# A change to a kernel

A Trainium2 kernel in raw Bass for eight cores. Each change is traced through the code before it is run; then its result is given, and at the end why.

## The inputs

From the reference program:

~~~python
D_MODEL = 1024
BATCH = 8
SEQ = 8192
DEPTH = 1
HG_HEADS = 4
HG_DK = 128
HG_DV = 128
HG_WIDTH = HG_HEADS * HG_DK
HG_VWIDTH = HG_HEADS * HG_DV
HG_CHUNK = 32
ATT_HEADS = 8
ATT_KV_HEADS = 2
ATT_GROUP = ATT_HEADS // ATT_KV_HEADS
ATT_HD = 64
ATT_WIDTH = ATT_HEADS * ATT_HD
ATT_KV_WIDTH = ATT_KV_HEADS * ATT_HD
WINDOW = 128
D_FF = 2816
CONV_W = 3
EPS = 1e-6
HG_Q0 = 0
HG_F0 = HG_Q0 + HG_WIDTH
HG_I0 = HG_F0 + HG_WIDTH
HG_G0 = HG_I0 + HG_VWIDTH
AT_Q0 = HG_G0 + HG_VWIDTH
AT_K0 = AT_Q0 + ATT_WIDTH
AT_V0 = AT_K0 + ATT_KV_WIDTH
GATE_A0 = AT_V0 + ATT_KV_WIDTH
GATE_B0 = GATE_A0 + D_MODEL
IN_COLS = GATE_B0 + D_MODEL
kernel_name = "hgrn2_swa_sink_gated_hybrid"
def setup_inputs(seed: int = 0) -> dict:
    key = jax.random.key(seed)
    ks = jax.random.split(key, 16)
    nrm = lambda k, shape, fan_in: jax.random.normal(k, shape, jnp.float32) * fan_in ** -0.5
    return {
        "x": jax.random.normal(ks[0], (BATCH, SEQ, D_MODEL), jnp.float32),
        "norm1_g": 1.0 + 0.02 * jax.random.normal(ks[1], (DEPTH, D_MODEL), jnp.float32),
        "w_in": nrm(ks[2], (DEPTH, D_MODEL, IN_COLS), D_MODEL),
        "hgrn_lb_logits": 0.1 * jax.random.normal(ks[3], (DEPTH + 1, HG_WIDTH), jnp.float32),
        "hgrn_out_g": 1.0 + 0.02 * jax.random.normal(ks[4], (DEPTH, HG_DV), jnp.float32),
        "q_norm_g": 1.0 + 0.02 * jax.random.normal(ks[5], (DEPTH, ATT_HD), jnp.float32),
        "k_norm_g": 1.0 + 0.02 * jax.random.normal(ks[6], (DEPTH, ATT_HD), jnp.float32),
        "attn_sinks": 0.5 * jax.random.normal(ks[7], (DEPTH, ATT_HEADS), jnp.float32),
        "w_branch_a": nrm(ks[8], (DEPTH, HG_VWIDTH, D_MODEL), HG_VWIDTH),
        "w_branch_b": nrm(ks[9], (DEPTH, ATT_WIDTH, D_MODEL), ATT_WIDTH),
        "w_out": nrm(ks[10], (DEPTH, D_MODEL, D_MODEL), D_MODEL),
        "norm2_g": 1.0 + 0.02 * jax.random.normal(ks[11], (DEPTH, D_MODEL), jnp.float32),
        "w_up": nrm(ks[12], (DEPTH, D_MODEL, 2 * D_FF), D_MODEL),
        "conv_w": nrm(ks[13], (DEPTH, CONV_W, D_FF), CONV_W),
        "conv_b": 0.02 * jax.random.normal(ks[14], (DEPTH, D_FF), jnp.float32),
        "w_down": nrm(ks[15], (DEPTH, D_FF, D_MODEL), D_FF),
    }
~~~

## The kernel

This version passes the check below. Parts that the changes do not touch are left out, as marked.

~~~python
from contextlib import ExitStack
import numpy as np
import ml_dtypes
import concourse.bass as bass
import concourse.mybir as mybir
from concourse.bass_utils import run_bass_kernel_spmd
F32 = mybir.dt.float32
BF16 = mybir.dt.bfloat16
AF = mybir.ActivationFunctionType
ALU = mybir.AluOpType
AX = mybir.AxisListType
N_CORES = 8
D = 1024
SEQ = 8192
T = 512
NB = T // 128
DFF = 2816
NFC = DFF // 128
EPS = 1e-6
MM = 0.2158
LEAD, SLACK, X1_FROM, XR_AT = 20.0, 10.0, 17, 3
DUE = ((0.0, 0.0), (0.2, 0.0), (2.4, 0.667), (3.2, 1.0))
HOLD, PATIENCE = 5.0, 0.8
BIAS_FIRST = -20.0
NORM_AT, MLP_AT, F_AFTER = (3, 4, 5, 6), (16, 18, 20, 21), ("aq", 2, 0)
BIAS = dict(w=-5.0, kt=-3.0, ot=-6.0, hT=-3.0, h2T=-3.0, ws=3.0, ys=3.0, x1s=1.0, sT=-1.0, osq=-1.0, eexp=-0.5, Rb=-0.5, sadd=-0.5, sdec=-0.5)
N_XT, N_W, N_XS, N_FA, N_BA, N_EF = 8, 9, 4, 8, 16, 3
CAP_A, CAP_F, CAP_FIRST = 5, 4, 8
DN_FROM = 34
HG_Q0, HG_F0, HG_I0, HG_G0, AT_Q0, AT_K0, GA0, GB0 = 0, 512, 1024, 1536, 2048, 2560, 2816, 3840
def _host_consts():
    c = {}
    bf = ml_dtypes.bfloat16
    c["ident"] = np.eye(128, dtype=np.float32).astype(bf)
    s = np.arange(128)[:, None]
    t = np.arange(128)[None, :]
    c["mask_st"] = (s <= t).astype(np.float32)
    blk = np.zeros((128, 128), dtype=np.float32)
    blk[:64, :64] = 1.0
    blk[64:, 64:] = 1.0
    c["blk64"] = blk.astype(bf)
    sm = np.ones((128, T), dtype=np.float32)
    sm[:, 0::128] = 0.0
    c["scanmask"] = sm.astype(bf)
    dm = np.zeros((128, 2, 2, 4, 128), dtype=np.float64)
    for kv in range(2):
        for g in range(4):
            hh = kv * 4 + g
            slope = 2.0 ** (-8.0 * (hh + 1) / 8.0)
            d_cur = (t - s).astype(np.float64)
            d_prev = d_cur + 128.0
            dm[:, kv, 1, g, :] = np.where(d_cur >= 0, -slope * d_cur, -30000.0)
            dm[:, kv, 0, g, :] = np.where(d_prev < 128, -slope * d_prev, -30000.0)
    c["dm"] = dm.astype(np.float32).astype(bf)
    return c
def _pieces():
    ps = []
    def add(kind, name, loads, perm=None):
        ps.append(dict(kind=kind, name=name, loads=loads, perm=perm))
    for nm, c0 in (("f", HG_F0), ("q", HG_Q0)):
        for j in range(2):
            add("A", (nm, j), [("w_in", 0, c0 + j * 256, 8, 0, 256)])
    for j in range(2):
        add("A", ("aq", j), [("w_in", 0, AT_Q0 + j * 128, 8, 0, 128), ("w_in", 0, AT_Q0 + 256 + j * 128, 8, 128, 128)], "q")
    add("A", ("akv", 0), [("w_in", 0, AT_K0, 8, 0, 256)])
    for j in range(2):
        add("A", ("i", j), [("w_in", j * 512, HG_I0, 4, 0, 512)])
    for j in range(2):
        add("A", ("g", j), [("w_in", 0, HG_G0 + j * 256, 8, 0, 256)])
    for j in range(8):
        add("A", ("gab", j), [("w_in", 0, GA0 + j * 128, 8, 0, 128), ("w_in", 0, GB0 + j * 128, 8, 128, 128)])
    for j in range(4):
        add("A", ("wab", j), [("w_a", 0, j * 256, 4, 0, 256), ("w_b", 0, j * 256, 4, 0, 256)])
    for hf in range(2):
        for j in range(2):
            add("A", ("wo", hf * 2 + j), [("w_out", j * 512, hf * 512, 4, 0, 512)])
# ... lines 77 to 105 left out
CF = dict(g1=(0, 8), g2=(8, 8), lbl=(16, 8), og=(24, 1), qg=(25, 1), kg=(26, 1), sink=(27, 4), gqrow=(32, 64), gkrow=(96, 64),
          cw=(160, 66), cb=(226, 22))
CFN = 248
CB = dict(ident=(0, 128), blk64=(128, 128), scan=(256, 512))
CBN = 768
class Ring:
    def __init__(self, n):
        self.free = [(i, None) for i in range(n)]
        self.slot = {}
        self.before = {}
        self.asking = []
    def take(self, key):
        i, held = self.free.pop(0)
        self.slot[key] = i
        self.before[key] = held
    def give(self, key):
        self.free.append((self.slot[key], key))
class Plan:
    LONG = dict(nsq=1.04, fsq=1.04, trc=.48, f_tanh=.48, q_tanh=.48, g_tanh=.48, ga_tanh=.48, gb_tanh=.48, lg=.52, exn=.52, exp=.52,
# ... lines 125 to 130 left out
    MOVE = dict(xn=1.65, xm=1.65, xr=1.65, x1=1.65, x1s=1.65, ys=1.65, hT=1.9, h2T=1.9, kt=1.0, ot=1.0, w=1.65, ws=1.65, wc=3.7)
    TABLES = dict(f_tanh=(0, 2), q_tanh=(0, 2), g_tanh=(0, 2), ga_tanh=(0, 2), gb_tanh=(0, 2), gelu=(2,), lg=(1,), aqln=(1,), rdln=(1,),
                  exn=(0, 1), exp=(0, 1), gdec=(0, 1), aqexp=(0, 1), eexp=(0, 1), rdexp=(0, 1))
    def __init__(self, ntile):
# ... lines 135 to 144 left out
        self.xs = Ring(N_XS)
        self.xt = Ring(N_XT)
        self.w = Ring(N_W)
        self.held = {"A": 0, "F": 0}
# ... lines 149 to 152 left out
    def later(self, when, what, *args):
        self.events.append((when, self.tick, what, args))
        self.tick += 1
        i = len(self.events) - 1
        while i and self.events[(i - 1) // 2] > self.events[i]:
            j = (i - 1) // 2
            self.events[i], self.events[j] = self.events[j], self.events[i]
            i = j
# ... lines 161 to 174 left out
    def go(self, chain):
        for ask in chain:
            kind = ask[0]
            if kind == "done":
                if ask[1] in self.fin:
                    continue
                self.await_.setdefault(ask[1], []).append(chain)
            elif kind == "slots":
                ring, keys = ask[1], ask[2:]
                if not ring.asking and len(ring.free) >= len(keys):
                    for k in keys:
                        ring.take(k)
                    continue
                ring.asking.append((keys, chain))
            elif kind == "room":
                self.queueing[ask[1]] = chain
            elif kind == "at":
                self.later(max(self.now, ask[1]), "go", chain)
            else:
                eng, key = ask
                self.queue[eng].append((self.now + (BIAS_FIRST if key[0] == "xn" and key[1] < 2 else BIAS.get(key[0], 0.0)), self.tick, key, chain, self.now))
                self.tick += 1
                self.idle.add(eng)
            return
    def give(self, ring, key):
        if ring is self.fa and ring.slot[key] >= N_FA and ("g", 1, 0) in self.end:
            return
        ring.give(key)
        if ring is self.fa and ("g", 1, 0) in self.end:
            ring.free = [f for f in ring.free if f[0] < N_FA]
        while ring.asking and len(ring.free) >= len(ring.asking[0][0]):
            keys, chain = ring.asking.pop(0)
            for k in keys:
                ring.take(k)
            self.later(self.now, "go", chain)
    def finish(self, key, chain):
        self.fin[key] = self.now
        for c in self.await_.pop(key, ()):
            self.go(c)
        if chain is not None:
            self.go(chain)
    def pick(self, eng):
# ... lines 217 to 221 left out
            def rank(e):
                t = self.TABLES.get(e[2][0])
                return e[0] + (0.0 if t is None or self.table in t else HOLD), e[1]
# ... lines 225 to 241 left out
        if eng == "dma":
            if key[0] != "wc":
                self.order["sp"].append(key)
            self.later(self.now + long + 2.2, "finish", key, chain)
        else:
            self.order[eng].append(key)
            if key[0] == "wc":
                self.later(self.now + long, "go", chain)
            else:
                self.later(self.now + long + 0.16, "finish", key, chain)
        self.later(self.now + long, "poke", eng)
    def cost(self, u):
        k = u[0]
        if k in ("f", "q", "aq", "k", "i", "g", "ga", "gb", "wo", "G", "V"):
            return 8 * MM
        if k == "v":
            return 32 * 0.0558
        if k in ("aqn", "kn", "N"):
            return MM
        if k == "sc":
            return 0.28
        if k in ("S", "U", "tr"):
            return 4 * 0.0558
        if k == "O":
            return 8 * 0.0558
        if k in ("av", "wa", "wb"):
            return 4 * MM
        if k == "dn":
            return min(8, NFC - 8 * u[3]) * 0.1092
        return 2.0
    def block(self, t, b, fill):
        fill = list(fill)
        n = max(1, len(fill) // 4)
        part = [fill[i * n:(i + 1) * n] for i in range(3)] + [fill[3 * n:]]
        out = []
        if t * NB + b > 0:
            out += [("sc", t, b, 0)]
        out += [("sc", t, b, 1)] + part[0] + [("S", t, b), ("U", t, b)] + part[1] + [("O", t, b)] + part[2]
        if b > 0:
            out += [("av", t, b - 1)]
        return out + part[3]
    def a_units(self, t):
        u = []
        if t < 2:
            for b in range(NB):
                u += ([("wu", 0, b)] if t == 0 else []) + [("tr", t, b, 0), ("tr", t, b, 1)]
        u += [("f", t, h) for h in range(4)] + [("q", t, h) for h in range(4)]
        for j in range(4):
            u.append(("aq", t, j))
            if j:
                u.append(("aqn", t, j - 1))
        u += [("k", t), ("aqn", t, 3), ("v", t), ("kn", t)]
        u += [("i", t, b) for b in range(4)] + [("g", t, h) for h in range(4)]
        fill = [(g, t, j) for j in range(8) for g in ("ga", "gb")]
        if t == 1:
            u += fill
            fill = []
        for b in range(NB):
            u += self.block(t, b, fill[3 * b:3 * b + 3])
        u += [("av", t, 3)] + fill[12:]
        for dc in range(8):
            u.append(("wa", t, dc))
            if dc > 1:
                u.append(("wb", t, dc - 2))
        u += [("wb", t, 6), ("wb", t, 7)]
        return u + [("wo", t, b, hf) for hf in range(2) for b in range(NB)]
    def f_units(self, t):
        u = []
        for c in range(NFC):
            u.append(("G", t, c))
            if c:
                u.append(("V", t, c - 1))
        u.append(("V", t, NFC - 1))
        return u + [("dn", t, q, j, b) for q in range(4) for j in range(3) for b in range(NB)]
    def needs(self, u):
        k, t = u[0], u[1]
        if k == "tr":
            return [("nmul", t, u[2])]
        if k in ("f", "q", "aq", "k", "v", "i", "g", "ga", "gb"):
            return [("trc", t, b, hf) for b in range(NB) for hf in range(2)] if t < 2 else [("hT", t, b) for b in range(NB)]
        if k == "aqn":
            return [("aqsq", t, u[2])]
        if k == "kn":
            return [("aqsq", t, 4)]
        if k == "sc":
            return [("aqmul", t, j) for j in range(4)] + ([("aqmul", t, 4)] if u[2] + u[3] else [("kncp", t)])
        if k == "S":
            return [("kd", t, h) for h in range(4)] + [("qs2", t, h) for h in range(4)]
        if k == "U":
            return [("kt", t, u[2]), ("icopy", t, u[2])]
        if k == "O":
            return [("sT", t, u[2]), ("Rb", t, u[2])]
        if k == "av":
            return [("eexp", t, u[2], kb, kv) for kb in ((1,) if t * NB + u[2] == 0 else (0, 1)) for kv in range(2)] + [("vcopy", t, 1)] + ([("vtcp", t)] if t and u[2] == 0 else [])
        if k == "wa":
            return [("gmix", t, b) for b in range(NB)]
        if k == "wb":
            return [("avmul", t, b, 1) for b in range(NB)]
        if k == "wo":
            return [("mxs", t, dc) for dc in range(8)]
        if k in ("G", "V"):
            return [("h2T", t, b) for b in range(NB)]
        if k == "dn":
            return [("fv", t, c) for c in range(8 * u[3], min(NFC, 8 * u[3] + 8))]
        return []
    def fills(self, u):
        return u[0] != "dn" or (u[3] == 0 and u[4] % 2 == 0)
    def ready(self, u):
        return (not self.fills(u) or len(self.bank.free) >= len(self.banks_of(u))) and all(k in self.fin for k in self.load_of.get(u, ())) \
            and all(n in self.fin for n in self.needs(u))
    def due(self, x):
        for (a0, f0), (a1, f1) in zip(DUE, DUE[1:]):
            if x < a1:
                return f0 + (x - a0) / (a1 - a0) * (f1 - f0)
        return DUE[-1][1] + x - DUE[-1][0]
    def choose(self):
# ... lines 358 to 366 left out
        if len(self.streams) == 2:
            late = self.spent[0] - LEAD - self.spent[1]
        else:
            late = self.due(self.spent[0] / self.full[0]) * self.full[1] - self.spent[1]
        rank = []
        for i, s in enumerate((one, two)):
            if s and self.ready(s[0]):
                ahead = late if i == 0 else -late
                if ahead < SLACK or not (two if i == 0 else one):
                    rank.append((ahead, i))
        if not rank:
            return None
# ... lines 379 to 382 left out
    def run_pe(self):
        while self.free["pe"] <= self.now + 1e-9 and self.streams:
# ... lines 385 to 387 left out
            if self.now > self.free["pe"] + 0.05:
                self.lost.append((round(self.free["pe"], 2), round(self.now - self.free["pe"], 2), u))
            if self.fills(u):
                for bk in self.banks_of(u):
                    self.bank.take(bk)
            self.order["pe"].append(u)
            self.start[u] = self.now
            self.free["pe"] = self.end[u] = self.now + self.cost(u)
            self.later(self.end[u] + 0.17, "unit", u)
            self.later(self.end[u], "poke", "pe")
    def run(self):
# ... lines 399 to 401 left out
        self.queue = {e: [] for e in ("act", "dve", "pool", "dma")}
# ... lines 403 to 409 left out
        if n > 1:
            for i in range(4):
                self.xt.take(("own", i))
        for t in range(min(2, n)):
            for b in range(NB):
# ... lines 415 to 418 left out
        while self.events:
# ... lines 420 to 428 left out
            self.run_pe()
        assert not self.streams, (self.now, [s[0] for s in self.streams[0] if s], [(n, r.asking[0][0]) for n, r in (("fa", self.fa), ("ba", self.ba), ("xt", self.xt), ("xs", self.xs), ("ef", self.ef)) if r.asking], [(u, [k for k in self.needs(u) if k not in self.fin]) for u in [s[0] for s in self.streams[0] if s]])
    def unit(self, u):
        self.finish(u, None)
        for key in self.load_of.get(u, ()):
            self.uses[key] -= 1
            if self.uses[key] == 0:
                self.last_use[key] = u
                self.go(self.drop(key))
        self.go(self.after(u))
    def weights(self):
# ... lines 440 to 443 left out
        self.uses = {}
        self.first = {"A": [], "F": []}
        def use(t, name, u):
            if (name, t) not in self.uses:
                self.first["F" if name[0] in ("up", "dn") else "A"].append((name, t))
                self.uses[name, t] = 0
            self.load_of.setdefault(u, []).append((name, t))
            self.uses[name, t] += 1
        for t in range(self.ntile):
            k = 0 if t < 2 else t
            for u in self.a_units(t):
# ... lines 455 to 462 left out
                elif nm in ("ga", "gb"):
                    use(k, ("gab", u[2]), u)
                elif nm in ("wa", "wb"):
                    use(k, ("wab", u[2] // 2), u)
                elif nm == "wo":
# ... lines 468 to 471 left out
    def keep(self, name):
        return 1 if name[0] == "dn" and self.pidx[name] - 27 >= DN_FROM else 0
    def fetch(self, kind):
        if kind == "F":
            yield "done", F_AFTER
        for key in self.first[kind]:
            while self.held[kind] >= (CAP_F if kind == "F" else CAP_FIRST if key[1] < 3 else CAP_A):
                yield "room", kind
            self.held[kind] += 1
            yield "slots", self.w, key
            self.go(self.bring(*key))
            if key[1] <= self.keep(key[0]):
                yield "done", ("issued",) + key
    def bring(self, name, t):
        if t <= self.keep(name):
            yield "done", ("xn", 0, 1)
            yield "pool", ("wc", name, t)
            self.finish(("issued", name, t), None)
            yield "dma", ("wc", name, t)
            self.finish((name, t), None)
            if t == self.keep(name):
                yield "dma", ("ws", name, t)
        else:
            yield "dma", ("w", name, t)
            self.finish((name, t), None)
    def drop(self, key):
        if key[1] == self.keep(key[0]):
            yield "done", ("ws",) + key
        self.give(self.w, key)
        kind = "F" if key[0][0] in ("up", "dn") else "A"
        self.held[kind] -= 1
        if kind in self.queueing:
            self.go(self.queueing.pop(kind))
    def norm_rows(self, t, b):
        yield "slots", self.xt, ("xn", t, b)
        yield "slots", self.xs, ("xa", t, b)
        yield "dma", ("xn", t, b)
# ... lines 509 to 513 left out
        yield "dve", ("nmul", t, b)
        self.give(self.xt, ("xn", t, b))
        if t >= 2:
            yield "done", ("gb", 0 if t == 2 else t - 1, 7)
            yield "dma", ("hT", t, b)
            self.give(self.xs, ("xa", t, b))
    def mlp_rows(self, t, b):
        yield "done", ("x1s", t, b)
        yield "slots", self.xt, ("xm", t, b)
        yield "slots", self.xs, ("xf", t, b)
        yield "dma", ("xm", t, b)
# ... lines 525 to 527 left out
        yield "dve", ("fmul", t, b)
        self.give(self.xt, ("xm", t, b))
        if t > 0:
            yield "done", ("V", t - 1, NFC - 1)
# ... lines 532 to 535 left out
    def rows(self, kind, t, b):
        yield "slots", self.xt, (kind, t, b)
        yield "dma", (kind, t, b)
    def decay(self, t, h):
# ... lines 540 to 552 left out
        yield "dve", ("gsm", t, h)
        yield "act", ("exn", t, h)
        self.go(self.queries(t, h))
        yield "act", ("exp", t, h)
        if t > 1:
            yield "done", ("U", 0 if t == 2 else t - 1, 3)
        yield "dve", ("kd", t, h)
        self.give(self.fa, ("lg", t, h))
        self.give(self.fa, ("kf", t, h))
        if all(("kd", t, i) in self.fin for i in range(4)):
            yield "act", ("gdec", t)
            for b in range(NB):
                self.go(self.turn(t, b))
            if t > 0:
                yield "done", ("sadd", t - 1, 3)
            self.go(self.state(t, 0))
    def queries(self, t, h):
        yield "done", ("q_mul", t, h)
        yield "dve", ("qs2", t, h)
        self.give(self.fa, ("cm", t, h))
    def turn(self, t, b):
        yield "slots", self.ba, ("kt", t, b)
        yield "dma", ("kt", t, b)
    def state(self, t, b):
        yield "dve", ("sdec", t, b)
        yield "slots", self.ba, ("Rb", t, b)
        yield "act", ("Rb", t, b)
    def scores(self, t, b, kb, kv):
        key = (t, b, kb, kv)
        yield "slots", self.fa, ("ef",) + key
        yield "dve", ("efadd",) + key
        self.give(self.bank, ("sc", t, b, kb, kv))
        yield "slots", self.ba, ("ep",) + key
        yield "act", ("eexp",) + key
        self.give(self.fa, ("ef",) + key)
    def copy_on(self, kind, t):
        if t < self.ntile:
            if t == 2:
                yield "done", ("sc", 0, 1, 0) if kind == "kncp" else ("av", 0, 0)
            elif t > 2:
                yield "done", ("sc", t - 2, 0, 0) if kind == "kncp" else ("av", t - 2, 0)
            yield "pool", (kind, t)
    def after(self, u):
        k, t = u[0], u[1]
        fa, ba, bank = self.fa, self.ba, self.bank
        first_mlp = (0, 0) if self.ntile == 1 else (1, 0)
        if k == "tr":
            b, hf = u[2:]
            if hf == 1:
                self.give(self.xs, ("xa", t, b))
            yield "act", ("trc", t, b, hf)
            self.give(bank, u)
        elif k == "f":
            h = u[2]
            yield "slots", fa, ("kf", t, h)
            yield "act", ("f_tanh", t, h)
            self.give(bank, u)
            self.go(self.decay(t, h))
            yield "dve", ("f_aff", t, h)
        elif k == "q":
            h = u[2]
            if t > 1:
                yield "done", ("O", 0 if t == 2 else t - 1, 3)
            yield "slots", fa, ("th", t, h)
            yield "act", ("q_tanh", t, h)
            yield "dve", ("q_mul", t, h)
            self.give(bank, u)
            self.give(fa, ("th", t, h))
        elif k in ("aq", "k"):
            j = u[2] if k == "aq" else 4
            yield "slots", ba, ("aqsq", t, j)
            yield "act", ("aqsq", t, j)
        elif k in ("aqn", "kn"):
            j = u[2] if k == "aqn" else 4
            self.give(ba, ("aqsq", t, j))
            yield "slots", fa, ("aqln", t, j)
            yield "act", ("aqln", t, j)
            self.give(bank, u)
            yield "act", ("aqexp", t, j)
            yield "dve", ("aqmul", t, j)
            self.give(bank, ("aq", t, j) if j < 4 else ("k", t))
            self.give(fa, ("aqln", t, j))
            if j == 4:
                self.go(self.copy_on("kncp", t + 1))
        elif k == "v":
            yield "act", ("vcopy", t, 0)
            yield "act", ("vcopy", t, 1)
            self.give(bank, u)
            self.go(self.copy_on("vtcp", t + 1))
        elif k == "i":
            yield "act", ("icopy", t, u[2])
# ... lines 644 to 651 left out
        elif k in ("ga", "gb"):
            yield "act", (k + "_tanh", t, u[2])
            self.give(bank, u)
            if k == "ga" and t != 1 and u[2] in NORM_AT:
                s = 2 if t == 0 else t + 1
                if s < self.ntile:
                    self.go(self.norm_rows(s, NORM_AT.index(u[2])))
        elif k == "sc":
            b, kb = u[2:]
            for kv in range(2):
                self.go(self.scores(t, b, kb, kv))
        elif k == "av":
            b = u[2]
            for kb in ((1,) if t * NB + b == 0 else (0, 1)):
# ... lines 666 to 672 left out
            for kv in range(2):
                yield "dve", ("avmul", t, b, kv)
                self.give(bank, u + (kv,))
            self.give(fa, ("rd", t, b))
        elif k == "S":
            b = u[2]
            yield "slots", ba, ("sT", t, b)
            yield "dve", ("sT", t, b)
            self.give(bank, u)
        elif k == "U":
            b = u[2]
            self.give(ba, ("kt", t, b))
            yield "done", ("Rb", t, b)
            yield "dve", ("sadd", t, b)
            self.give(bank, u)
            if b + 1 < NB:
                self.go(self.state(t, b + 1))
        elif k == "O":
            b = u[2]
            self.give(ba, ("sT", t, b))
            self.give(ba, ("Rb", t, b))
            yield "slots", fa, ("nl", t, b)
            yield "act", ("osq", t, b)
            yield "dve", ("ored", t, b)
            self.give(fa, ("nl", t, b))
            yield "dve", ("oeps", t, b)
            yield "pool", ("opow", t, b)
            yield "slots", ba, ("on", t, b), ("ot", t, b)
            yield "dve", ("omul", t, b)
            self.give(bank, u)
            yield "dma", ("ot", t, b)
            self.give(ba, ("on", t, b))
            for h in range(4):
                yield "done", ("g_mul", t, h)
            yield "dve", ("gmix", t, b)
            self.give(ba, ("ot", t, b))
        elif k == "wa":
            yield "done", ("ga_tanh", t, u[2])
            yield "dve", ("mxa", t, u[2])
            self.give(bank, u)
        elif k == "wb":
            dc = u[2]
            yield "done", ("gb_tanh", t, dc)
            yield "dve", ("mxb", t, dc)
            self.give(bank, u)
            if t == 1 and dc == 7:
                for i in range(4):
                    self.give(self.xt, ("own", i))
            if dc == XR_AT:
                for b in range(NB):
                    self.go(self.rows("xr", t, b))
            yield "done", ("mxa", t, dc)
            yield "pool", ("mxs", t, dc)
        elif k == "wo":
            b, hf = u[2:]
            yield "done", ("xr", t, b)
            yield "dve", ("res", t, b, hf)
            self.give(bank, u)
            if hf == 1:
                yield "dma", ("x1s", t, b)
                self.give(self.xt, ("xr", t, b))
                if t == 0:
                    self.go(self.mlp_rows(0, b))
        elif k == "G":
            c = u[2]
            yield "slots", self.ef, (t, c)
            self.go(self.halo_in(t, c))
            yield "act", ("fid", t, c)
            yield "done", ("hin", t, c)
            yield "dve", ("fs1", t, c)
            self.go(self.halo_out(t, c))
            yield "dve", ("fs2", t, c)
            self.give(bank, u)
            yield "act", ("gelu", t, c)
        elif k == "V":
            c = u[2]
            yield "done", ("gelu", t, c)
            yield "dve", ("fv", t, c)
            self.give(bank, u)
            if X1_FROM <= c < X1_FROM + NB:
                self.go(self.rows("x1", t, c - X1_FROM))
            if c in MLP_AT and t + 1 < self.ntile:
                self.go(self.mlp_rows(t + 1, MLP_AT.index(c)))
            yield "done", ("hout", t, c)
            self.give(self.ef, (t, c))
        elif k == "dn" and u[3] == 2 and u[4] % 2:
            q = u[2]
            for b in (u[4] - 1, u[4]):
                yield "done", ("x1", t, b)
                yield "dve", ("yadd", t, q, b)
                if q == 3:
                    self.go(self.out(t, b))
            self.give(bank, self.banks_of(u)[0])
    def out(self, t, b):
        yield "dma", ("ys", t, b)
        self.give(self.xt, ("x1", t, b))
    def halo_in(self, t, c):
        if t > 0:
            yield "done", ("hout", t - 1, c)
        yield "pool", ("hin", t, c)
    def halo_out(self, t, c):
        yield "pool", ("hout", t, c)
    def count(self):
# ... lines 776 to 781 left out
        for k in self.order["pe"]:
            for bk in self.banks_of(k):
                s = "bank%d" % self.bank.slot[bk]
                n[s] = n.get(s, 0) + 1
                self.counts[bk] = self.counts[k] = (s, n[s])
        slots = {"xn": (self.xt, "xt"), "xr": (self.xt, "xt"), "x1s": (self.xt, "xt"), "xm": (self.xt, "xt"), "x1": (self.xt, "xt"), "ys": (self.xt, "xt")}
        same = {"x1s": "xr", "ys": "x1"}
        for e in ("sp", "pool"):
# ... lines 790 to 804 left out
    def banks_of(self, u):
        if u[0] == "wu":
            return []
        if u[0] in ("sc", "av"):
            return [u + (kv,) for kv in range(2)]
        if u[0] == "dn":
            return [u[:3] + (u[4] // 2,)]
        return [u]
READ_BY = {"f": "f_tanh", "q": "q_mul", "i": "icopy", "g": "g_mul", "S": "sT", "U": "sadd", "O": "omul",
           "ga": "ga_tanh", "gb": "gb_tanh", "wa": "mxa", "wb": "mxb", "wo": "res", "G": "fs2", "V": "fv", "dn": "yadd", "sc": "efadd",
           "av": "avmul", "tr": "trc"}
class Engine:
    def __init__(self, h, sems):
        self.h = h
        self.sems = sems
        self.met = {}
    def wait_ge(self, sem, value):
        if self.met.get(sem, 0) < value:
            self.met[sem] = value
            self.h.wait_ge(self.sems[sem], value)
def build_program(seq=SEQ):
    ntile = seq // T
    nc = bass.Bass("TRN2", target_bir_lowering=False, dynamic_dma_scratch_size=4096)
    dt_in = lambda name, shape, dt=F32: nc.dram_tensor(name, list(shape), dt, kind="ExternalInput").ap()
# ... lines 829 to 837 left out
    y_d = nc.dram_tensor("y", [seq, D], F32, kind="ExternalOutput").ap()
    wscr = nc.dram_tensor("wscr", [npiece, 128, 2048], BF16, kind="Internal").ap()
    x1_d = nc.dram_tensor("x1scr", [seq, D], F32, kind="Internal").ap()
    with ExitStack() as es:
        def sb(name, shape, dt):
            return es.enter_context(nc.sbuf_tensor(name, list(shape), dt))
        def several(name, n, shape, dt):
            return [sb(f"{name}{i}", [128] + list(shape), dt) for i in range(n)]
# ... lines 846 to 850 left out
        def cfv(n_):
            return cft[:, CF[n_][0]:CF[n_][0] + CF[n_][1]]
        def cbv(n_):
            return cbt[:, CB[n_][0]:CB[n_][0] + CB[n_][1]]
# ... lines 855 to 879 left out
        wt = several("w", N_W, [2048], BF16)
        xt = several("xt", N_XT, [D], F32)
        xs = several("xs", N_XS, [D], BF16)
        fa = several("fa", N_FA, [T], F32)
        ba = several("ba", N_BA, [T], BF16)
        ef = several("ef", N_EF, [2, T + 1], F32)
        banks = [es.enter_context(nc.psum_tensor(f"psum{i}", [128, 512], F32)) for i in range(8)]
        x1v = [xt[plan.xt.slot["own", i] if ntile > 1 else 7][:].bitcast(BF16).rearrange("p (a n) -> p a n", a=4) for i in range(4)]
        class Set:
            pass
        own = []
        for i in range(2):
            o = Set()
# ... lines 893 to 896 left out
            else:
                o.hT, o.qs, o.gs, o.kd = h2T, act[:, 16:20, :], x1v[0], x1v[1]
                o.vtm, o.qn, o.mixT, o.gbuf = x1v[2], x1v[3], act[:, 0:8, :], act[:, 8:16, :]
            own.append(o)
        def of(t):
            return own[1 if t == 1 else 0]
        def prior(t):
            return None if t < 2 else 0 if t == 2 else t - 1
        def done(*key):
            return plan.counts[key]
        def bank(*key):
            return banks[plan.bank.slot[key]]
        def FA(*key):
            i = plan.fa.slot[key]
            return fa[i] if i < N_FA else ef[(i - N_FA) // 2][:, (i - N_FA) % 2, 0:T]
        def BA(*key):
            return ba[plan.ba.slot[key]]
        def wtile(*key):
            return wt[plan.w.slot[key]]
        def cut(b):
            return slice(b * 128, (b + 1) * 128)
# ... lines 918 to 920 left out
        sems = {n_: es.enter_context(nc.semaphore("s_" + n_)) for n_ in names}
        block = es.enter_context(nc.Block())
        def loaded(e, u):
            for key in plan.load_of[u]:
                name, t = key
                e.wait_ge(*done("w" if ("w",) + key in plan.counts else "wc", name, t))
# ... lines 927 to 949 left out
                e.wait_ge(*done("g_mul", *a))
            elif k in ("kf", "lg"):
                e.wait_ge(*done("kd", *a))
            elif k == "cm":
                e.wait_ge(*done("qs2", *a))
            elif k == "aqln":
                e.wait_ge(*done("aqmul", *a))
            elif k == "ef":
                e.wait_ge(*done("eexp", *a))
            elif k == "rd":
                e.wait_ge(*done("avmul", *a, 1))
            else:
                e.wait_ge(*done("ored", *a))
        def ba_read(e, *key):
            was = plan.ba.before[key]
            if was is None:
                return
            k, a = was[0], was[1:]
            if k == "aqsq":
                e.wait_ge(*(done("aqn", *a) if a[1] < 4 else done("kn", a[0])))
            elif k == "kt":
                e.wait_ge(*done("U", *a))
            elif k == "ep":
                e.wait_ge(*done("av", a[0], a[1], a[3]))
            elif k == "on":
                e.wait_ge(*done("ot", *a))
            elif k == "ot":
                e.wait_ge(*done("gmix", *a))
            else:
                e.wait_ge(*done("O", *a))
        def xs_read(e, *key):
            was = plan.xs.before[key]
            if was is None:
                return
            k, t, b = was
            if k == "xa" and t < 2:
                e.wait_ge(*done("tr", t, b, 1))
            else:
                e.wait_ge(*done("hT" if k == "xa" else "h2T", t, b))
        def xt_read(e, *key):
            was = plan.xt.before[key]
            if was is None:
                return
            k, a = was[0], was[1:]
            if k == "own":
                e.wait_ge(*done("wb", 1, 7))
            elif k == "xr":
                e.wait_ge(*done("x1s", *a))
            elif k == "x1":
                e.wait_ge(*done("ys", *a))
            else:
                e.wait_ge(*done("nmul" if k == "xn" else "fmul", *a))
        def slot_used(e, *key):
            was = plan.w.before[key]
            if was is None:
                return
            u = plan.last_use[was]
            e.wait_ge(*done(*u))
            if ("ws",) + was in plan.counts:
                e.wait_ge(*done("ws", *was))
        def sp_program(h):
            e = Engine(h, sems)
            def inc(inst, *key):
                inst.then_inc(sems[done(*key)[0]], 16)
            first = True
            for key in plan.order["sp"]:
                k, a = key[0], key[1:]
                if k == "xn":
                    t, b = a
                    xt_read(e, *key)
                    r0 = t * T + b * 128
                    inc(h.dma_start(out=xt[plan.xt.slot[key]][:], in_=x_d[r0:r0 + 128, :]), *key)
                    if (t, b) == (0, 1):
                        h.dma_start(out=mask_st[:], in_=c_mask).then_inc(sems["mask"], 16)
                    if (t, b) == (0, 3):
                        h.dma_start(out=dm[:], in_=c_dm.rearrange("p a b g t -> p a b (g t)")).then_inc(sems["dm"], 16)
                        h.dma_start(out=gB[1][:], in_=c_g[1]).then_inc(sems["gB1"], 16)
                elif k == "hT":
                    t, b = a
                    e.wait_ge(*done("nmul", t, b))
                    e.wait_ge(*done("gb", prior(t), 7))
                    inc(h.dma_start(out=of(t).hT[:, :, cut(b)], in_=xs[plan.xs.slot["xa", t, b]][:], transpose=True), *key)
                elif k == "kt":
                    t, b = a
                    ba_read(e, *key)
                    e.wait_ge(*done("kd", t, 3))
                    inc(h.dma_start(out=h4(BA(*key)[:]), in_=of(t).kd[:, b, :], transpose=True), *key)
                elif k == "ot":
                    t, b = a
                    ba_read(e, *key)
                    e.wait_ge(*done("omul", *a))
# ... lines 1041 to 1052 left out
                elif k == "xr":
                    t, b = a
                    xt_read(e, *key)
                    r0 = t * T + b * 128
                    inc(h.dma_start(out=xt[plan.xt.slot[key]][:], in_=x_d[r0:r0 + 128, :]), *key)
                elif k == "x1s":
                    t, b = a
                    r0 = t * T + b * 128
                    e.wait_ge(*done("res", t, b, 1))
                    inc(h.dma_start(out=x1_d[r0:r0 + 128, :], in_=xt[plan.xt.slot["xr", t, b]][:]), *key)
                elif k == "xm":
                    t, b = a
                    xt_read(e, *key)
                    r0 = t * T + b * 128
                    e.wait_ge(*done("x1s", t, b))
                    inc(h.dma_start(out=xt[plan.xt.slot[key]][:], in_=x1_d[r0:r0 + 128, :]), *key)
                elif k == "h2T":
                    t, b = a
# ... lines 1071 to 1076 left out
                elif k == "x1":
# ... lines 1078 to 1080 left out
                    e.wait_ge(*done("x1s", t, b))
                    inc(h.dma_start(out=xt[plan.xt.slot[key]][:], in_=x1_d[r0:r0 + 128, :]), *key)
                elif k == "ys":
                    t, b = a
                    r0 = t * T + b * 128
                    e.wait_ge(*done("yadd", t, 3, b))
                    inc(h.dma_start(out=y_d[r0:r0 + 128, :], in_=xt[plan.xt.slot["x1", t, b]][:]), *key)
            for b in range(NB):
                e.wait_ge(*done("ys", ntile - 1, b))
            for i in range(N_XT):
                e.wait_ge("xt%d" % i, max(v for s, v in plan.counts.values() if s == "xt%d" % i))
        def act_program(h):
            e = Engine(h, sems)
# ... lines 1094 to 1101 left out
            def go(inst, *key):
                inst.then_inc(sems[key[0]], 1)
            for key in plan.order["act"]:
# ... lines 1105 to 1107 left out
                if k in ("nsq", "fsq"):
# ... lines 1109 to 1113 left out
                    if t > 0:
                        e.wait_ge(*done("nmul" if w == 0 else "fmul", t - 1, b))
                    go(h.activation(out=xs[plan.xs.slot[u]][:], in_=xt[plan.xt.slot[x]][:], func=AF.Square, scale=1.0 / 32.0, accum_out=nst[w][:, b, 0:1]), *key)
                elif k == "trc":
                    _, b, hf = a
# ... lines 1119 to 1163 left out
                elif k == "vcopy":
# ... lines 1165 to 1171 left out
                    if t > 1:
                        e.wait_ge(*done("av", t - 2, 3, 1))
                    go(h.activation(out=vtz2[t % 2][kv][:, 1:NB + 1, vs], in_=h4(bank("v", t)[:])[:, :, vs], func=AF.Copy), *key)
                elif k == "icopy":
# ... lines 1176 to 1228 left out
        def dve_program(h):
# ... lines 1230 to 1247 left out
            def go(inst, *key):
                inst.then_inc(sems[key[0]], 1)
            for key in plan.order["dve"]:
# ... lines 1251 to 1259 left out
                elif k in ("nmul", "fmul"):
# ... lines 1261 to 1264 left out
                    u = ("xa" if w == 0 else "xf",) + a
                    go(h.scalar_tensor_tensor(out=xs[plan.xs.slot[u]][:], in0=xt[plan.xt.slot[x]][:], scalar=nst[w][:, b, 2:3], in1=gB[w][:], op0=ALU.mult, op1=ALU.mult), *key)
                elif k == "ddcp":
                    e.wait_ge("zero", 8)
# ... lines 1269 to 1282 left out
                elif k == "g_mul":
                    if prior(t) is not None:
                        e.wait_ge(*done("wa", prior(t), 7))
                    e.wait_ge(*done("g_tanh", *a))
                    go(h.scalar_tensor_tensor(out=o.gs[:, a[1], :], in0=FA("gt", *a)[:], scalar=1.0, in1=bank("g", *a)[:], op0=ALU.add, op1=ALU.mult), *key)
# ... lines 1288 to 1320 left out
                elif k == "aqmul":
                    j = a[1]
                    e.wait_ge(*done("aqexp", *a))
                    if j < 4:
                        e.wait_ge("qg", 1)
                        if prior(t) is not None:
                            e.wait_ge(*done("wb", prior(t), 7))
                        go(h.scalar_tensor_tensor(out=o.qn[:, j, :], in0=bank("aq", t, j)[:], scalar=qg[:, 0:1], in1=FA("aqln", *a)[:], op0=ALU.mult, op1=ALU.mult), *key)
                    else:
# ... lines 1330 to 1339 left out
                elif k == "rdadd":
# ... lines 1341 to 1343 left out
                    e.wait_ge("sink", 1)
                    e.wait_ge(*done("av", *a))
                    sink = sinkexp[hs[1 - kv], :].rearrange("p (g o) -> p g o", o=1).broadcast_to([64, 4, 128])
                    go(h.tensor_tensor(out=h4(FA("rd", t, b)[hs[kv], :]), in0=h4(bank("av", *a)[hs[1 - kv], :]), in1=sink, op=ALU.add), *key)
                elif k == "avmul":
                    _, b, kv = a
                    e.wait_ge(*done("rdexp", t, b))
                    go(h.tensor_tensor(out=o.qn[hs[kv], :, cut(b)], in0=h4(bank("av", *a)[hs[kv], :]), in1=h4(FA("rd", t, b)[hs[kv], :]), op=ALU.mult), *key)
                elif k == "sT":
                    ba_read(e, "sT", *a)
# ... lines 1354 to 1369 left out
                    go(h.tensor_tensor(out=S32[:], in0=S32[:], in1=h4(bank("U", *a)[:]), op=ALU.add), *key)
# ... lines 1371 to 1386 left out
                    go(h.tensor_tensor(out=h4(BA("on", *a)[:]), in0=h4(bank("O", *a)[:]), in1=rstd, op=ALU.mult), *key)
# ... lines 1388 to 1394 left out
                elif k == "mxa":
                    e.wait_ge(*done("ga_tanh", *a))
                    e.wait_ge(*done("wa", *a))
                    m = o.mixT[:, a[1], :]
                    go(h.scalar_tensor_tensor(out=m, in0=m, scalar=1.0, in1=bank("wa", *a)[:], op0=ALU.add, op1=ALU.mult), *key)
                elif k == "mxb":
                    e.wait_ge(*done("gb_tanh", *a))
                    e.wait_ge(*done("wb", *a))
                    m = o.gbuf[:, a[1], :]
                    go(h.scalar_tensor_tensor(out=m, in0=m, scalar=1.0, in1=bank("wb", *a)[:], op0=ALU.add, op1=ALU.mult), *key)
                elif k == "res":
                    _, b, hf = a
                    e.wait_ge(*done("xr", t, b))
                    e.wait_ge(*done("wo", *a))
                    x = xt[plan.xt.slot["xr", t, b]][:, hf * 512:(hf + 1) * 512]
                    go(h.scalar_tensor_tensor(out=x, in0=bank("wo", *a)[:], scalar=0.5, in1=x, op0=ALU.mult, op1=ALU.add), *key)
                elif k == "fs1":
# ... lines 1412 to 1430 left out
                elif k == "yadd":
                    _, q, b = a
                    e.wait_ge(*done("x1", t, b))
                    e.wait_ge(*done("dn", t, q, b // 2))
                    x = xt[plan.xt.slot["x1", t, b]][:, q * 256:(q + 1) * 256]
                    go(h.tensor_tensor(out=x, in0=bank("dn", t, q, b // 2)[:, (b % 2) * 256:(b % 2 + 1) * 256], in1=x, op=ALU.add), *key)
        def pool_program(h):
            e = Engine(h, sems)
            h.memset(epsc[:], EPS).then_inc(sems["eps"], 1)
            h.memset(mhalf[:], -0.5).then_inc(sems["mh"], 1)
            first = True
            def go(inst, *key):
                inst.then_inc(sems[key[0]], 1)
            for key in plan.order["pool"]:
                k, a = key[0], key[1:]
                if first and k != "wc":
                    first = False
                    h.memset(S32[:], 0.0).then_inc(sems["zero"], 1)
                    for i_ in range(2):
# ... lines 1450 to 1476 left out
                elif k == "vtcp":
                    t = a[0]
                    e.wait_ge(*done("vcopy", t - 1, 1))
                    if t > 1:
                        e.wait_ge(*done("av", t - 2, 0, 1))
                    for kv in range(2):
                        vs = slice(kv * 64, (kv + 1) * 64)
# ... lines 1484 to 1492 left out
                elif k == "mxs":
                    t, dc = a
                    e.wait_ge(*done("mxa", *a))
                    e.wait_ge(*done("mxb", *a))
                    m = of(t).mixT[:, dc, :]
                    go(h.tensor_tensor(out=m, in0=m, in1=of(t).gbuf[:, dc, :], op=ALU.add), *key)
                elif k == "hin":
                    t, c = a
# ... lines 1501 to 1517 left out
        def pe_program(h):
            e = Engine(h, sems)
            def fill(inst, *bk):
                inst.then_inc(sems[done(*bk)[0]], 1)
            def h_ready(t):
                for b in range(NB):
                    if t < 2:
                        e.wait_ge(*done("trc", t, b, 0))
                        e.wait_ge(*done("trc", t, b, 1))
                    else:
                        e.wait_ge(*done("hT", t, b))
            def product(u, w, c0, src, stride=256):
                for kc in range(8):
                    inst = h.matmul(bank(*u)[:], lhsT=w[:, kc * stride + c0:kc * stride + c0 + 128], rhs=src[:, kc, :], start=kc == 0, stop=kc == 7)
                fill(inst, *u)
            for u in plan.order["pe"]:
                k, t = u[0], u[1]
# ... lines 1535 to 1546 left out
                if k == "tr":
# ... lines 1548 to 1551 left out
                    for c4 in range(4):
                        inst = h.matmul(bank(*u)[:, cut(c4)], lhsT=x[:, cut(hf * 4 + c4)], rhs=ident, start=True, stop=True)
                    fill(inst, *u)
                elif k in ("f", "q", "aq", "g"):
                    h_ready(t)
# ... lines 1557 to 1638 left out
                elif k == "wo":
                    _, b, hf = a
                    ws = [wtile(*key) for key in plan.load_of[u]]
                    for dc in range(8):
                        e.wait_ge(*done("mxs", t, dc))
                        inst = h.matmul(bank(*u)[:], lhsT=o.mixT[:, dc, cut(b)], rhs=ws[dc // 4][:, (dc % 4) * 512:(dc % 4 + 1) * 512], start=dc == 0, stop=dc == 7)
                    fill(inst, *u)
# ... lines 1646 to 1659 left out
        def _(h):
            sp_program(h)
        @block.scalar
        def _(h):
            act_program(h)
        @block.vector
        def _(h):
            dve_program(h)
        @block.gpsimd
        def _(h):
            pool_program(h)
        @block.tensor
        def _(h):
            pe_program(h)
    build_program.plan = plan
    return nc
def _in_maps(inputs, seq, n_cores):
# ... lines 1677 to 1682 left out
    def put(n_, a):
        cf[:, CF[n_][0]:CF[n_][0] + CF[n_][1]] = a
# ... lines 1685 to 1688 left out
    put("qg", np.tile(f("q_norm_g")[0], 2).reshape(128, 1))
    put("kg", np.tile(f("k_norm_g")[0], 2).reshape(128, 1))
# ... lines 1691 to 1699 left out
    shared["c_g"] = np.stack([np.tile(f("norm1_g")[0], (128, 1)), np.tile(f("norm2_g")[0], (128, 1))])
# ... lines 1701 to 1706 left out
def kernel(**inputs):
    nc = build_program(SEQ)
    maps = _in_maps(inputs, SEQ, N_CORES)
    res_ = run_bass_kernel_spmd(nc, maps, core_ids=list(range(N_CORES)))
    out = np.stack([np.asarray(r["y"], dtype=np.float32) for r in res_.results], axis=0)
    return out
~~~

## The check

Each version is built for the chip and then run in the instruction-level simulator with its race detector on. The run must end, and the outputs must be finite and agree with the reference within bounds. A version can fail by a data race, a semaphore race, a deadlock, NaN or inf, wrong values, a read of memory that it has not written, or a refusal by the build. The simulator fills memory that was never written with NaN and refuses most reads of bytes that still belong to an earlier tile. The race detector takes semaphore waits and drains, with what follows from them, as order. Queue order serves between TensorE's matmuls and transposes, except in the row-tile case below; on another engine it does not order a compute instruction's write after an earlier compute instruction's read, whatever the distance. It also counts as data races, when nothing orders them, two engines on one PSUM bank and 32-partition quadrant, reads included; two matmuls from different row tiles of one tiling mode into one bank and quadrant; and two Pool instructions in which different Q7 cores both read or both write the same 16 partitions, the cores being counted from each operand's start partition. A wait on an engine's compute instruction covers its earlier compute instructions. Most reads of SBUF or PSUM bytes last written under another tensor's name are refused, padding included.

## Change 1, to the kernel above

~~~diff
--- before.py
+++ after.py
@@ -18,7 +18,7 @@
 NFC = DFF // 128
 EPS = 1e-6
 MM = 0.2158
-LEAD, SLACK, X1_FROM, XR_AT = 20.0, 10.0, 17, 3
+LEAD, SLACK, X1_FROM, XR_AT = 20.0, 10.0, 17, 6
 DUE = ((0.0, 0.0), (0.2, 0.0), (2.4, 0.667), (3.2, 1.0))
 HOLD, PATIENCE = 5.0, 0.8
 BIAS_FIRST = -20.0
@@ -28,6 +28,7 @@
 CAP_A, CAP_F, CAP_FIRST = 5, 4, 8
 DN_FROM = 34
 HG_Q0, HG_F0, HG_I0, HG_G0, AT_Q0, AT_K0, GA0, GB0 = 0, 512, 1024, 1536, 2048, 2560, 2816, 3840
+OWN_READ = (("wa", 1, 7), ("U", 1, 3), ("O", 1, 3), ("wb", 1, 7))
 def _host_consts():
     c = {}
     bf = ml_dtypes.bfloat16
@@ -294,16 +295,17 @@
         u += [("i", t, b) for b in range(4)] + [("g", t, h) for h in range(4)]
         fill = [(g, t, j) for j in range(8) for g in ("ga", "gb")]
         if t == 1:
-            u += fill
-            fill = []
+            u += fill[:8]
+            fill = fill[8:]
         for b in range(NB):
-            u += self.block(t, b, fill[3 * b:3 * b + 3])
-        u += [("av", t, 3)] + fill[12:]
+            u += self.block(t, b, fill[b:b + 1] if t == 1 else fill[3 * b:3 * b + 3])
+        u += [("av", t, 3)] + fill[4 if t == 1 else 12:]
+        first, then = ("wb", "wa") if t < 2 else ("wa", "wb")
         for dc in range(8):
-            u.append(("wa", t, dc))
+            u.append((first, t, dc))
             if dc > 1:
-                u.append(("wb", t, dc - 2))
-        u += [("wb", t, 6), ("wb", t, 7)]
+                u.append((then, t, dc - 2))
+        u += [(then, t, 6), (then, t, 7)]
         return u + [("wo", t, b, hf) for hf in range(2) for b in range(NB)]
     def f_units(self, t):
         u = []
@@ -595,6 +597,8 @@
     def after(self, u):
         k, t = u[0], u[1]
         fa, ba, bank = self.fa, self.ba, self.bank
+        if u in OWN_READ:
+            self.give(self.xt, ("own", OWN_READ.index(u)))
         first_mlp = (0, 0) if self.ntile == 1 else (1, 0)
         if k == "tr":
             b, hf = u[2:]
@@ -715,9 +719,6 @@
             yield "done", ("gb_tanh", t, dc)
             yield "dve", ("mxb", t, dc)
             self.give(bank, u)
-            if t == 1 and dc == 7:
-                for i in range(4):
-                    self.give(self.xt, ("own", i))
             if dc == XR_AT:
                 for b in range(NB):
                     self.go(self.rows("xr", t, b))
@@ -992,7 +993,7 @@
                 return
             k, a = was[0], was[1:]
             if k == "own":
-                e.wait_ge(*done("wb", 1, 7))
+                e.wait_ge(*done(*OWN_READ[a[0]]))
             elif k == "xr":
                 e.wait_ge(*done("x1s", *a))
             elif k == "x1":
~~~

### Trace

1. Hunks in order.
 - `XR_AT` goes 3 to 6, so the `xr` loads are asked for at `wb` 6.
 - `OWN_READ` names one PE unit per own slot: `x1v[0..3]`, held in four `xt` slots.
 - `a_units`: tile 1 issues 8 gate units before its blocks, one inside each block and 4 after. For t < 2, `wb` leads `wa`.
 - `after` gives each own slot back at its `OWN_READ` unit, and the old give of all four after `mxb` 1,7 goes.
 - `xt_read` makes the next user of an own slot wait for that unit.

2. Gate units of tile 1. `fill` has 16 entries, ga/gb for j = 0..7. `fill[:8]` takes j = 0..3 and leaves 8. Block b takes `fill[b:b+1]`: b=0 ga4, b=1 gb4, b=2 ga5, b=3 gb5. Then `fill[4:]` is ga6, gb6, ga7, gb7. In `block`, `n = max(1, 0)` = 1, so the unit is `part[0]` and the other parts are empty. Every unit appears once, and gb 1,7 is still the last of them.

3. Order of `first`/`then`. Trips give wb0, wb1, wb2, wa0, wb3, wa1, ..., wb7, wa5, then wa6, wa7. Does anything fall out? Each index 0..7 appears once for both names. Piece `wab` j still serves columns 2j and 2j+1 for both, so the fetch order of pieces is unchanged.

4. Own slot 0 is `o.gs` of tile 1. `g_mul` writes it, `needs` puts `gmix` before `wa`, and `g_mul` of a later tile guards the other set's `gs` in the same way with `done("wa", prior(t), 7)`. So `wa` is its last reader, and wa 1,7 is the last `wa`. PE order covers earlier ones; the Trainium skill, in the TensorE page, says matmuls start and complete in program order. The slot wait is on wa 1,7 itself, so the new wb/wa order does not leave it short.

5. Own slot 1 is `o.kd`. Its readers are the `kt` DMA, `in_=of(t).kd[:, b, :]`, and the S matmuls. The block puts S before U, and each U needs `("kt", t, b)`. Could a `kt` transfer still be reading when U 1,3 completes? U 1,0 to U 1,3 each follow their own `kt`, so all four have ended. The plan keeps the next `kd` behind `("U", ..., 3)` in the same way. U 1,3 is the right limit.

6. Own slot 2 is `o.vtm`, written by `icopy`. U needs `icopy`, and O follows U in each block. O 1,3 therefore comes after both U 1,3 and all earlier O units on PE. The operand lines of U and O are left out, but no other unit's needs name `icopy`, and `av` takes `vcopy`, which writes `vtz2`. No later reader is visible.

7. Own slot 3 is `o.qn`. `aqmul` writes it, sc reads, `avmul` overwrites it, wb reads it. wb 1,7 ends that, as `aqmul` assumes for later tiles. `wa` running after it reads gs. The DVE writes are ordered through the PE's needs on `avmul`.

8. Release against program. `give` appends `(slot, ("own", i))`, so the next taker's `before` is `("own", i)`, and `e.wait_ge(*done(*OWN_READ[a[0]]))` resolves to the bank semaphore and count of that unit. `counts` covers every PE key. `after(u)` starts on the unit's finish, so the plan emits the DMA later than the awaited unit; no cycle arises on SP. The order of takers may change, but each `xr`, `xm` or `x1` load calls `xt_read`, as far as printed (`x1` partly left out).

9. `mxs` chain. For t < 2, `wb` finishes first and its chain stops at `yield "done", ("mxa", t, dc)`. Its bank was given after `mxb`, so nothing is held. The later wa runs `mxa` and wakes it. The pool code waits for both `mxa` and `mxb` before it adds `mixT` and `gbuf`, so swapping the order creates no early read.

10. Weights: can later use of `gab` 4..7 by tile 1 starve tile 0? Pieces of tiles 0 and 1 share key t=0, at most 8 held. wo0 and wo1 fit with gab6, gab7 and wab0..3, so they require gb 1,5 to be finished. From the end, gb 1,5 starts about 13.8 (wo) + 13.8 (wa, wb) + 6.9 (four gates) + 2.6 (rest of block 3 and av 3) + 1.7 = 39 µs before the total. Tile 0 stops at 13.8 µs before its total. If the lead rule with LEAD 20 and SLACK 10 governs this pair, tile 1 may go on until 10 behind, at 23.8 before the total: enough. wo2 and wo3 need gb 1,7, starting 29 before the end, with tile 0 at 6.9: enough too. `choose` is partly left out.

11. `xt` space. Four slots are own. `xr` 0 takes up to four others and gives them at `x1s`; `xr` 1 is asked for at wb 1,6, when slots 1 and 2 have been freed; slots 3 and 0 follow at wb 1,7 and wa 1,7, neither of which needs an xt slot. wb does not wait for `xr`. `xm` 0 needs an `xs` slot, which `xa` of tile 2 frees after gb 0,7. No circular hold appears.

12. `h2T` is tile 1's `hT`, now read until the late gb 1,7. Could `h2T` of tile 0 be written before? The guard in that branch is left out. On printed lines, x1s 0,b follows wo 0,b,1, whose pieces wo2 and wo3 cannot be held with gab7 and every wab piece unreleased; tile 1 uses wab only after gb 1,7. PE order thus puts gb 1,7 ahead, and `xm`, `fmul` and the transpose follow by semaphore.

13. `mixT`, `gbuf` and `qs` of tile 1 lie in `act` at 0:8, 8:16, 16:20, disjoint; moving gate tanhs among the blocks overlaps none. `ga_tanh` uses no `fa` slot, so block-ring demand is unchanged in kind. `opow` and related statistics guards are partly left out and are not judged.

14. Forecast: each early release matches the last reader and the wait moves with it. The riskiest new access is the DMA into own slot 1 right after U 1,3, closed by `e.wait_ge(*done(*OWN_READ[a[0]]))` and U's need on `kt`. The remaining doubt is a stall in the plan or an unseen wait that counted on the old order. A pass is expected.

Verdict before the run: it passes the check (chance of passing: 82 in 100).

### Result

The version passed the check.

## Why change 1 passed

A near version failed with a data race:

~~~text
RaceCondition: Single-core race (core 0)
WRITE(xt0) without proper synchronization with prior op READ(xt0) which is PE instruction #1125, but this WRITE is only synchronized with PE instructions through #1112. The current op is SDMA packets on HWDGE queue of SP (qSPDynamicHW) engines 0,1,2,3,4,5,6,7,8,9,10,11,12,13,14,15 (#73 on engine 0).
Prior Instruction I-22857 :  PE Matmult out=[dt.float32@psum5_set:[[512, 128], [1, 512]]] in=[dt.bfloat16@xt0_set:[[2048, 128], [1, 512]], dt.bfloat16@w4_set+128:[[2048, 128], [1, 128]]] start_tensor_calc=True stop_tensor_calc=False tile_size=(128, 128) tile_position=(0, 0) 
[cut]
~~~

From that version to this one:

~~~diff
--- before.py
+++ after.py
@@ -19,5 +19,5 @@
 EPS = 1e-6
 MM = 0.2158
-LEAD, SLACK, X1_FROM, XR_AT = 20.0, 10.0, 17, 3
+LEAD, SLACK, X1_FROM, XR_AT = 20.0, 10.0, 17, 6
 DUE = ((0.0, 0.0), (0.2, 0.0), (2.4, 0.667), (3.2, 1.0))
 HOLD, PATIENCE = 5.0, 0.8
@@ -29,4 +29,5 @@
 DN_FROM = 34
 HG_Q0, HG_F0, HG_I0, HG_G0, AT_Q0, AT_K0, GA0, GB0 = 0, 512, 1024, 1536, 2048, 2560, 2816, 3840
+OWN_READ = (("wa", 1, 7), ("U", 1, 3), ("O", 1, 3), ("wb", 1, 7))
 def _host_consts():
     c = {}
@@ -597,4 +598,6 @@
         k, t = u[0], u[1]
         fa, ba, bank = self.fa, self.ba, self.bank
+        if u in OWN_READ:
+            self.give(self.xt, ("own", OWN_READ.index(u)))
         first_mlp = (0, 0) if self.ntile == 1 else (1, 0)
         if k == "tr":
@@ -717,7 +720,4 @@
             yield "dve", ("mxb", t, dc)
             self.give(bank, u)
-            if t == 1 and dc == 7:
-                for i in range(4):
-                    self.give(self.xt, ("own", i))
             if dc == XR_AT:
                 for b in range(NB):
@@ -994,5 +994,5 @@
             k, a = was[0], was[1:]
             if k == "own":
-                e.wait_ge(*done("wb", 1, 7))
+                e.wait_ge(*done(*OWN_READ[a[0]]))
             elif k == "xr":
                 e.wait_ge(*done("x1s", *a))
~~~

The likeliest place to break is own slot 0, tile 1's `o.gs`: it is read by `wa`, and tile 1 now issues `wb` 7 before `wa` 5, 6 and 7. Here `xt_read` waits with `e.wait_ge(*done(*OWN_READ[a[0]]))`, and entry 0 is `("wa", 1, 7)`, the last such reader.

The near version had the same unit order but still waited on `done("wb", 1, 7)`. Its message shows an SP DMA writing `xt0` against a PE matmul #1125 reading it, while the write is ordered only through #1112. The operand, bfloat16 at offset 0 of `xt0` with 512 columns, against `w4_set+128`, fits the first matmul of an odd `wa` after `wb` 7. That it is `wa` 5 or 7 is likely; the message names no unit.

In the passing kernel before the change, `wa` led and `wb` 1,7 came last, so that wait covered every `wa`. The rule is from the check: a wait on an engine's compute instruction covers its earlier compute instructions, not later ones. The TensorE page puts matmul completion in program order, so `wa` 1,7 ends the reads of `gs`. For entries 1 to 3 the printed needs and unit order show no later reader; that `O` itself reads `o.vtm` is in lines left out, but `O` 1,3 comes after `U` 1,3 in any case.

On a chip. No chip run of this version is shown, and a pass in the simulator leaves that open.

The trace in hindsight. The forecast was right; step 4 decided it, by naming `wa` 1,7 as last reader of `gs`.

Step 8, "`counts` covers every PE key": the four `wu` units get no count, since `banks_of` returns `[]`; no `OWN_READ` unit is affected.

Step 10, "23.8 before the total": tile 0's total holds four `wu` units at 2.0 and lacks one `sc` of 0.28, so it is about 7.7 larger. If spent time sums `cost`, the limit is about 16.1 before tile 1's total; there is more room and the conclusion stands.

Steps 5, 6, 10, 11, 12 and 13 lean partly on left-out lines. The pass settles the planning stall and the hidden-guard doubts for this build in the simulator.

To carry over. When two unit groups are reordered on one queue, recheck each release and wait that used the formerly last unit to stand for all readers, and give each buffer the unit that reads it last.
